# A change to a kernel

A Trainium2 kernel in raw Bass. Each change is traced through the code before it is run; then its result is given, and at the end why.

## The inputs

From the reference program:

~~~python
D_MODEL = 2048
BATCH = 1
SEQ = 128
DEPTH = 4
DEC_BATCH = 1
DEC_SEQ = 256
PAST_LEN = 128
GRID_W = 64
N_MIXERS = 3
N_A = (DEPTH + 2) // 3
N_B = (DEPTH + 1) // 3
N_C = DEPTH // 3
NORM_EPS = 1e-6
MLA_HEADS = 16
QK_NOPE = 128
QK_ROPE = 64
V_HEAD = 128
KV_LORA = 512
MLA_WIDTH = MLA_HEADS * V_HEAD
MLA_NQ = MLA_HEADS * (QK_NOPE + QK_ROPE)
MLA_IN = MLA_NQ + KV_LORA + QK_ROPE + MLA_WIDTH
ROPE_BASE = 10000.0
Q_BLOCK = 128
S5_WIDTH = D_MODEL
S5_GROUP = 16
S5_GROUPS = S5_WIDTH // S5_GROUP
S5_STATE = 64
DT_MIN = 1e-3
DT_MAX = 1e-1
GLA_HEADS = 4
GLA_DK = D_MODEL // 2 // GLA_HEADS
GLA_DV = D_MODEL // GLA_HEADS
GATE_RANK = 16
GATE_NORM = 16.0
GLA_CHUNK = 64
GLA_NK = GLA_HEADS * GLA_DK
GLA_NV = GLA_HEADS * GLA_DV
GLA_IN = 2 * GLA_NK + 2 * GLA_NV + 2 * GATE_RANK
kernel_name = "hybrid_diffusion_mla_s5_gla_step"
~~~

The reference program's inputs, by name, type and shape:

~~~text
x_prompt: float32 [1, 128, 2048]
x_sample: float32 [1, 256, 2048]
cache_mla_ckv: float32 [1, 2, 128, 512]
cache_mla_krope: float32 [1, 2, 128, 64]
state_s5: float32 [1, 1, 2, 128, 64, 2]
state_gla: float32 [1, 1, 2, 4, 256, 512]
c: float32 [1, 2048]
c_ctx: float32 [2048]
ada_w: float32 [4, 2048, 6144]
ada_b: float32 [4, 6144]
norm_pre: float32 [4, 2048]
norm_post: float32 [4, 2048]
mla_w_in: float32 [2, 2048, 5696]
mla_kv_norm: float32 [2, 512]
mla_w_ukv: float32 [2, 512, 4096]
mla_w_out: float32 [2, 2048, 2048]
s5_w_in: float32 [1, 2048, 4096]
s5_a_re: float32 [1, 2, 128, 64]
s5_a_im: float32 [1, 2, 128, 64]
s5_log_dt: float32 [1, 2, 128]
s5_b_re: float32 [1, 2, 128, 64, 16]
s5_b_im: float32 [1, 2, 128, 64, 16]
s5_c_re: float32 [1, 2, 128, 16, 64]
s5_c_im: float32 [1, 2, 128, 16, 64]
s5_d: float32 [1, 2048]
s5_w_glu: float32 [1, 2048, 2048]
s5_b_glu: float32 [1, 2048]
s5_w_out: float32 [1, 2048, 2048]
gla_w_in: float32 [1, 2048, 6176]
gla_w_g2: float32 [1, 2, 16, 1024]
gla_b_g: float32 [1, 2, 1024]
gla_norm: float32 [1, 512]
gla_w_out: float32 [1, 2048, 2048]
~~~

## The kernel

This version passes the check below. Parts that the changes do not touch are left out, as marked.

~~~python
from contextlib import ExitStack
import numpy as np
import concourse.bass as bass
from concourse import mybir
ALU = mybir.AluOpType
ACT = mybir.ActivationFunctionType
AX = mybir.AxisListType
F32 = mybir.dt.float32
U32 = mybir.dt.uint32
F32R = mybir.dt.float32r
P = 128
D = 2048
KT = D // P
CTX, LAT, PAST = 128, 256, 128
TOK = CTX + LAT
NT = TOK // P
COND = ((0, 0, CTX), (1, CTX, TOK))
TILE_COND = (0, 1, 1)
DEPTH = 4
EPS = 1e-6
GC = 512
HEADS, NOPE, ROPE, VH, LORA = 16, 128, 64, 128, 512
NQ = HEADS * (NOPE + ROPE)
KEYS = CTX + LAT + PAST
SM_SCALE = float(NOPE + ROPE) ** -0.5
ROPE_BASE, GRID_W = 10000.0, 64
SG, SC, SN, ST = 128, 16, 64, 8
SCH = TOK // ST
SCX = CTX // ST
GH, GDK, GDV, GRANK, GCH = 4, 256, 512, 16, 64
# ... lines 31 to 42 left out
    half = ROPE // 2
# ... lines 44 to 52 left out
        first = d % half < half // 2
# ... lines 54 to 81 left out
    at, n = {}, ADA_START
# ... lines 83 to 90 left out
def ring_order(layers):
    after_ = ada_after(layers)
    ring = [("ada", a, s) for a in range(ADA_START) for s in range(4)]
    for name, groups, _ in layer_jobs(layers):
        for g in range(groups):
            for s in range(4):
                ring.append((name, g, s))
                if (name, g) in after_:
                    ring.append(("ada", after_[name, g], s))
# ... lines 100 to 111 stand in the diff
    with ctx:
        def sb(name, shape, dt=F32):
            return ctx.enter_context(nc.sbuf_tensor(name, shape, dt))
        def sem(name):
            return ctx.enter_context(nc.semaphore(name))
        raw = sb("raw", [P, 4, 4, GC])
        with nc.sbuf_tensor("w_hi", [P, 2, 4, GC], F32R) as w_hi, nc.sbuf_tensor("w_lo", [P, 2, 4, GC], F32R) as w_lo:
            pass
        mrow = sb("mrow", [P, 8 * 2 * GC])
        ident = sb("ident", [P, P])
        vecs = sb("vecs", [P, 4, P])
        mod = sb("mod", [P, DEPTH, 48, 2])
        silu_pad = sb("silu_pad", [P, 2 * KT + 30])
        silu_c = silu_pad[:, 0:2 * KT].rearrange("p (k c) -> p k c", c=2)
        small = sb("small", [P, 64])
        arena = sb("arena", [P, ARENA])
        with nc.sbuf_tensor("hT_lo", [P, KT, TOK], F32R) as hT_lo, nc.sbuf_tensor("hT_hi", [P, KT, TOK], F32R) as hT_hi:
            pass
        scratch = sb("scratch", [P, 2 * KT * TOK])
        h32 = scratch[:, 0:KT * TOK].rearrange("p (a b) -> p a b", a=KT)
# ... lines 132 to 138 left out
        def nth(l):
            return sum(1 for m in layers if m < l and m % 3 == l % 3)
        def view(at, *shape):
            n = int(np.prod(shape))
            assert at + n <= ARENA, (at, shape)
            v = arena[:, at:at + n]
            if len(shape) == 2:
                return v.rearrange("p (a b) -> p a b", a=shape[0])
            if len(shape) == 3:
                return v.rearrange("p (a b c) -> p a b c", a=shape[0], b=shape[1])
            if len(shape) == 5:
                return v.rearrange("p (a b c d e) -> p a b c d e", a=shape[0], b=shape[1], c=shape[2], d=shape[3])
            if len(shape) == 4:
                return v.rearrange("p (a b c d) -> p a b c d", a=shape[0], b=shape[1], c=shape[2])
            return v
        banks = [ctx.enter_context(nc.psum_tensor(f"bank{i}", [P, 512], F32)) for i in range(8)]
# ... lines 155 to 162 left out
        h_ready = sem("h_ready")
        h_hi_ready = sem("h_hi_ready")
        sums_ready = sem("sums_ready")
        bank_taken = [sem(f"bank_taken{m}") for m in range(4)]
        stage_done = sem("stage_done")
# ... lines 168 to 173 left out
        stage_names = stage_list(layers)
        def after(name):
            return 3 * (stage_names.index(name) + 1)
# ... lines 177 to 179 left out
            def at(self, name):
                assert stage_names[self.n] == name, (stage_names[self.n], name)
                self.eng.drain().then_inc(stage_done, 1)
                self.n += 1
                self.eng.wait_ge(stage_done, 3 * self.n)
        def chunk(name, g, s):
            return DENSE[name, g, s]
        def taken_before(name, g, m):
            return sum(banks_used(k[0]) > m for k in groups_[:groups_.index((name, g))])
# ... lines 189 to 216 left out
        def load_job(sp, name, groups, weight, col0, cols=GC):
            load_parts(sp, name, weight, col0, cols, 0, 4 * groups)
        def load_parts(sp, name, weight, col0, cols, first, end):
            wv = weight.rearrange("(s k p) n -> s p k n", k=4, p=P)
# ... lines 221 to 229 stand in the diff
                        pe.wait_ge(bank_taken[m], taken_before(name, g, m))
                    if s == 0 and bank_wait:
                        bank_wait(m)
                    for k in range(4):
                        kt = 4 * s + k
                        first, last = kt == 0, kt == KT - 1
                        if tiles is not None:
                            width = tiles[m]
                            at = sum(tiles[:m])
                            for n, (wp, hp) in enumerate(((w_hi, hT_hi), (w_hi, hT_lo), (w_lo, hT_hi))):
                                mm = nc.tensor.matmul(banks[m][0:width, 0:TOK], wp[:, slot, k, at:at + width],
                                                      hp[:, kt, :], start=(first and n == 0), stop=(last and n == 2))
                        else:
                            for n, (hp, wp) in enumerate(((hT_hi, w_hi), (hT_hi, w_lo), (hT_lo, w_hi))):
                                mm = nc.tensor.matmul(banks[m][:, 0:cols], hp[:, kt, m * P:(m + 1) * P],
                                                      wp[:, slot, k, 0:cols],
                                                      start=(first and n == 0), stop=(last and n == 2))
                    if s == 3:
                        mm.then_inc(sums_ready, 1)
                if s < 3:
                    mm.then_inc(chunk_used, 1)
                if ahead:
                    ahead(s)
                if (name, g) in ADA_AFTER:
                    pe_ada_part(pe, ADA_AFTER[name, g], s)
                if between:
                    between(s)
        def pe_ada_part(pe, a, s):
# ... lines 258 to 260 left out
            for k in range(4):
                at = 2 * (4 * s + k)
                mm = nc.tensor.matmul(banks[4][32 * k:32 * k + 32, :], silu_pad[:, at:at + 32], raw_of("ada", a, s)[:, k, :],
# ... lines 264 to 268 left out
        def pe_ada_turn(pe, a):
            pe.wait_ge(ada_copied, a + 1)
            if a - 1 in ADA_READ:
                pe.wait_ge(ada_turned, a + ada_reads(a))
            for j in range(4):
                at = 8 * (a % ADA_LAYER) + 2 * j
                nc.tensor.matmul(banks[5][:, at:at + 2], ada_rows(a)[:, j * P:(j + 1) * P], ada_pick, start=True, stop=True)
            nc.tensor.drain().then_inc(ada_turned, 1)
# ... lines 277 to 327 left out
        def stream(eng, name, write=None, between=None, ahead=None):
            groups = [j[1] for j in jobs if j[0] == name][0]
            for g in range(groups):
                for s in range(1, 5):
                    if ahead:
                        ahead(g, s)
                    if s < 4:
                        split_chunk(eng, name, g, s)
                    else:
                        split_next(eng, name, g)
                    if s == 1 and eng == "act" and (name, g - 1) in ADA_AFTER:
                        act_ada(ADA_AFTER[name, g - 1])
                    if between:
                        between(g, s)
                if write:
                    write(g)
            if eng == "act" and (name, groups - 1) in ADA_AFTER:
                act_ada(ADA_AFTER[name, groups - 1])
        def bank_ready(eng, name, g, m):
            eng.wait_ge(sums_ready, SUMS[name, g] + m + 1)
# ... lines 348 to 353 stand in the diff
                h_splits[eng] += 1
                if eng == "act":
                    nc.scalar.activation(hT_hi[:, k, :], h32[:, k, :], ACT.Copy)
# ... lines 357 to 363 stand in the diff
               "norm_post": (1, 0), "gla_b_g": (1, 64), "ada0": (2, 0), "ada1": (3, 0)}
        rows_v = view(6656, 4, P)
        def vec(name, at=0, n=16):
# ... lines 367 to 386 left out
        v_sb = scratch[:, 10240:12288].rearrange("p (b t v) -> p b t v", b=2, t=4)
# ... lines 388 to 400 stand in the diff
        sm = small[:, 16:24]
        eps_c = small[:, 63:64]
# ... lines 403 to 416 left out
        G_scale = view(22752, KT, 2)
        INPUT_LOADS = 12
        rows_zero = sem("rows_zero")
        result_out = sem("result_out")
        MLA_LOADS = 7
        def pe_program(pe):
            st = Stages(nc.tensor)
            pe.wait_ge(inputs_in, 16 * INPUT_LOADS)
            for a in range(4):
                mm = nc.tensor.transpose(banks[0][:, a * P:(a + 1) * P], rows_v[:, a, :], ident[:, :])
            mm.then_inc(rows_turned, 1)
            pe.wait_ge(silu_ready, 1)
            for a in range(ADA_START):
                pe_ada(pe, a)
# ... lines 431 to 469 stand in the diff
                    if (g, s) == (4, 0):
                        pe_ada_turn(pe, 11)
                    pe_s5_ahead(pe, 4 * g + s)
                return step if l == 0 else None
# ... lines 474 to 480 stand in the diff
                group_sums(pe, f"gate{l}", g, [P] * 4, between=lambda s, g=g: pe_keys(pe, l, 4 * g + s))
# ... lines 482 to 484 left out
        def pe_keys(pe, l, n):
            base = nth(l)
# ... lines 487 to 557 left out
        heads_done = sem("heads_done")
# ... lines 559 to 576 left out
        def pe_attention(pe, st, l):
# ... lines 578 to 617 left out
            for h in range(HEADS):
# ... lines 619 to 634 left out
                pe.wait_ge(kv_copied, 2 * base + 4 * pair + 4)
                if h:
                    pe.wait_ge(heads_done, n)
                v_ = v_sb[:, pair % 2, :, hh * VH:(hh + 1) * VH]
                nc.tensor.matmul(banks[6][:, 0:CTX], v_[:, 0, :], pT[:, 0, 0:CTX], start=True, stop=True)
                for kk in range(3):
# ... lines 641 to 649 stand in the diff
            act.wait_ge(vecs_ready, 1)
# ... lines 651 to 654 left out
            for a in range(ADA_START):
                act_ada(a)
                act_s5_fills(act, a)
# ... lines 658 to 708 stand in the diff
                    bank_ready(nc.scalar, f"q{l}", g, m)
                    act_copy(qn[:, 2 * g + m, :], banks[m][:, 0:TOK])
# ... lines 711 to 714 left out
            def ahead(g, s):
                if l == 0:
                    act_s5_ahead(act, 4 * g + s - 1)
# ... lines 718 to 753 left out
            for h in range(HEADS):
# ... lines 755 to 758 left out
                act.wait_ge(probsT_ready, base + h + 1)
                act_copy(pT[:, 1:3, :], banks[4][:, :].rearrange("p (a b) -> p a b", a=2))
# ... lines 761 to 769 stand in the diff
            nc.vector.memset(silu_pad[:, 2 * KT:], 0.0)
# ... lines 771 to 779 left out
# ... lines 780 to 836 stand in the diff
                nc.vector.tensor_copy(qr[:, g, :], banks[2][:, 0:TOK])
                bank_free(nc.vector, 2)
# ... lines 839 to 890 left out
            for h in range(HEADS):
# ... lines 892 to 897 left out
                dve.wait_ge(probsT_ready, base + h + 1)
# ... lines 899 to 903 left out
# ... lines 904 to 913 stand in the diff
        g_gate = view(6144, GH, 2, 2, TOK)
        g_res = view(6144, KT, TOK)
# ... lines 916 to 937 left out
        x_back = sem("x_back")
# ... lines 939 to 962 left out
        g_gated = sem("g_gated")
        g_ctx_stored = sem("g_ctx_stored")
        def pe_gla(pe, st, l):
# ... lines 966 to 979 left out
            def after_unit(h):
                def wait(m):
                    if m < NT:
                        pe.wait_ge(g_o_normed, NT * h + m + 1)
                    else:
                        pe.wait_ge(g_sc_act, 2 * h + 2)
                return wait
            def turning(h):
                def between(s):
                    if s < 2:
# ... lines 990 to 996 stand in the diff
                group_sums(pe, f"va{l}", g, None)
            pe_unit(pe, l, 0)
            group_sums(pe, f"r0_{l}", 0, [P] * 4, bank_wait=after_unit(0))
            pe_unit(pe, l, 1)
            group_sums(pe, f"r1_{l}", 0, [P] * 4, bank_wait=after_unit(1), between=turning(0))
# ... lines 1002 to 1006 left out
            group_sums(pe, f"r2_{l}", 0, [P] * 4, bank_wait=after_unit(2))
            pe_unit(pe, l, 3)
            group_sums(pe, f"r3_{l}", 0, [P] * 4, bank_wait=after_unit(3), between=turning(2))
            for q in range(4):
# ... lines 1011 to 1019 stand in the diff
                pe.wait_ge(g_o_normed, NT * (h + 1))
                pe.wait_ge(g_sc_act, 2 * (h + 1))
                pe.wait_ge(g_sc_dve, 2 * (h + 1))
            if q >= 2:
                pe.wait_ge(g_gated, n - 1)
            for t in range(NT):
                mm = nc.tensor.transpose(banks[6 + q % 2][:, t * P:(t + 1) * P], g_o[h % 2][:, t, q * P:(q + 1) * P], ident[:, :])
# ... lines 1027 to 1086 left out
        def act_gla(act, st, l):
            def qk_write(name, which, h):
                def write(g):
                    if h:
                        act.wait_ge(g_o_turned, 4 * (h - 1))
                    for m in range(2):
                        bank_ready(nc.scalar, f"{name}{l}", g, m)
                        act_copy(g_qk[:, 0, which, m, :], banks[m][:, 0:TOK])
                        bank_free(nc.scalar, m)
                return write
            def v_write(name):
                def write(g):
                    for t in range(2):
                        bank_ready(nc.scalar, f"{name}{l}", g, t)
                        act_copy(g_v[:, g, t, :], banks[t][:, :])
                        bank_free(nc.scalar, t)
                return write
            def r_write(h):
                def write(g):
                    for m in range(4):
                        bank_ready(nc.scalar, f"r{h}_{l}", g, m)
                        nc.scalar.activation(g_res[:, 4 * h + m, :], banks[m][:, 0:TOK], ACT.Silu)
                        nc.scalar.drain().then_inc(g_r_ready, 1)
                        nc.scalar.drain().then_inc(bank_taken[m], 1)
# ... lines 1111 to 1131 left out
                def between(g, s):
                    if g == group and s == 2:
                        decays(h, 0)
                    if g == group and s == 3:
                        decays(h, 1)
# ... lines 1137 to 1159 left out
            act_unit(act, 2)
# ... lines 1161 to 1169 stand in the diff
                first, second = slice(d * GCH, (d + 1) * GCH), slice((1 - d) * GCH, (2 - d) * GCH)
# ... lines 1171 to 1174 left out
            act_copy(g_kdT, banks[3][:, :].rearrange("p (d n) -> p d n", d=2)).then_inc(g_kd_copied, 1)
# ... lines 1176 to 1184 left out
        def dve_gla(dve, st, l):
# ... lines 1186 to 1192 left out
                def write(g):
                    if h:
                        dve.wait_ge(g_o_turned, 4 * h)
                    for m in range(2, 4):
                        bank_ready(v, f"{name}{l}", g, m)
                        v.tensor_copy(g_qk[:, 1, which, m - 2, :], banks[m][:, 0:TOK])
                        bank_free(v, m)
                return write
            def v_write(name):
                def write(g):
                    bank_ready(v, f"{name}{l}", g, 2)
                    v.tensor_copy(g_v[:, g, 2, :], banks[2][:, :])
                    bank_free(v, 2)
# ... lines 1206 to 1277 left out
            def gate(h, half):
                for q in (2 * half, 2 * half + 1):
                    dve.wait_ge(g_o_turned, 4 * h + q + 1)
                    dve.wait_ge(g_r_ready, 4 * h + q + 1)
                    v.tensor_tensor(g_res[:, 4 * h + q, :], banks[6 + q % 2][:, 0:TOK], g_res[:, 4 * h + q, :], ALU.mult)\
                        .then_inc(g_gated, 1)
# ... lines 1284 to 1320 left out
            dve_unit(dve, 2)
# ... lines 1322 to 1335 stand in the diff
            for d in range(2):
# ... lines 1337 to 1350 left out
            for t in range(NT):
                dve.wait_ge(g_ssq_ready, NT * h + t + 1)
# ... lines 1353 to 1355 left out
                                       in1=g_gamma, op0=ALU.mult, op1=ALU.mult).then_inc(g_o_normed, 1)
# ... lines 1357 to 1370 stand in the diff
                nc.gpsimd.dma_start(g_w2[d * GRANK:(d + 1) * GRANK, d, :], w["gla_w_g2"][0, d]).then_inc(g_small, 16)
            nc.gpsimd.dma_start(g_mask, consts["gla_mask"]).then_inc(g_small, 16)
            nc.gpsimd.dma_start(g_edge, consts["gla_edge"]).then_inc(g_small, 16)
            nc.gpsimd.dma_start(g_gamma, w["gla_norm"][0:1, :].broadcast_to([P, GDV])).then_inc(g_small, 16)
# ... lines 1375 to 1393 left out
        first_junk = mrow[:, 4096:6144]
# ... lines 1395 to 1686 left out
        def dve_s5_out_weights(dve, hb):
# ... lines 1688 to 1700 left out
            for d in range(2):
# ... lines 1702 to 1704 left out
                last = v.scalar_tensor_tensor(out=im, in0=im, scalar=-1.0, in1=t[:, 0], op0=ALU.mult, op1=ALU.subtract)
# ... lines 1706 to 1789 left out
        SCE = SCH + 2
        s5_u = view(12800, SG, SCE)
        s5_z = view(12800, KT, TOK)
        s5_gate_back = view(6400, KT, TOK)
# ... lines 1794 to 1830 left out
# ... lines 1831 to 1837 stand in the diff
# ... lines 1838 to 1882 left out
# ... lines 1883 to 1889 stand in the diff
# ... lines 1890 to 1900 left out
            for half in range(2):
                for d in range(2):
                    for r in range(2):
                        at = 64 * d + 32 * half
# ... lines 1905 to 1918 stand in the diff
# ... lines 1919 to 1970 left out
        def act_s5(act, st, l):
# ... lines 1972 to 2004 left out
# ... lines 2005 to 2023 stand in the diff
# ... lines 2024 to 2059 left out
        def dve_s5(dve, st, l):
# ... lines 2061 to 2087 left out
            dve.wait_ge(state_turned, 1)
# ... lines 2089 to 2106 stand in the diff
            nc.gpsimd.dma_start(ident[:, :], consts["ident"]).then_inc(inputs_in, 16)
# ... lines 2108 to 2125 left out
            for l in layers:
# ... lines 2127 to 2132 left out
                    pool_mla(pool, l)
# ... lines 2134 to 2146 stand in the diff
            nc.gpsimd.dma_start(gamma, w["mla_kv_norm"][j:j + 1, :].broadcast_to([P, LORA])).then_inc(small_in, 16)
# ... lines 2148 to 2150 left out
            pool.wait_ge(kv_normed, nth(l) + 1)
# ... lines 2152 to 2155 left out
        def sp_program(sp):
# ... lines 2157 to 2159 left out
            for l in layers:
# ... lines 2161 to 2178 left out
                if l % 3 == 2:
                    w_in = w["gla_w_in"][j]
                    load_job(sp, f"glr{l}", 1, w_in, 2 * GH * GDK + 2 * D, 2 * GRANK)
                    for pair, name in enumerate("ab"):
                        load_job(sp, f"q{name}{l}", 1, w_in, pair * GC)
                        load_job(sp, f"k{name}{l}", 1, w_in, GH * GDK + pair * GC)
                        load_job(sp, f"v{name}{l}", 2, w_in, 2 * GH * GDK + 2 * pair * GC)
# ... lines 2186 to 2191 stand in the diff
        block.gpsimd(pool_program)
# ... lines 2193 to 2197 left out
_OUTS = [(1, CTX, D), (1, LAT, D), (1, 2, CTX, LORA), (1, 2, CTX, ROPE), (1, 1, 2, SG, SN, 2), (1, 1, 2, GH, GDK, GDV)]
# ... lines 2199 to 2206 left out
    outs = [nc.dram_tensor(f"out_{i}", shape, F32, kind="ExternalOutput").ap() for i, shape in enumerate(_OUTS)]
# ... lines 2208 to 2211 left out
~~~

## The check

Each version is built for the chip and then run in the instruction-level simulator with its race detector on. The run must end, and the outputs must be finite and agree with the reference within bounds. A version can fail by a data race, a semaphore race, a deadlock, NaN or inf, wrong values, a read of memory that it has not written, or a refusal by the build. The simulator fills memory that was never written with NaN and refuses most reads of bytes that still belong to an earlier tile.

## Change 1, to the kernel above

~~~diff
--- before.py
+++ after.py
@@ -100,12 +100,9 @@
     return ring
 def stage_list(layers):
     names = []
-    kinds = {0: ("attended", "split"),
-             1: ("projected", "gated_y", "glu", "split"), 2: ("attended", "split")}
     for l in layers:
-        names += [f"norm{l}.{s}" for s in ("stats", "scales", "scaled", "turned0", "copied0", "turned1", "copied1", "split")]
-        names += [f"mix{l}.{s}" for s in kinds[l % 3]]
-        names += [f"out{l}.{s}" for s in ("gate_copied", "projected", "stats", "rstd", "added")]
+        if l % 3 == 1:
+            names.append(f"mix{l}.projected")
     return names
 def build(nc, ins, outs, consts, layers=range(DEPTH)):
     ctx = ExitStack()
@@ -221,9 +218,11 @@
             for n in range(first, end):
                 g, s = n // 4, n % 4
                 load_part(sp, name, g, s, wv[s, :, :, col0 + g * cols:col0 + (g + 1) * cols], cols)
-        def group_sums(pe, name, g, tiles, cols=GC, bank_wait=None, between=None, ahead=None):
+        def group_sums(pe, name, g, tiles, cols=GC, bank_wait=None, between=None, ahead=None, inputs=None):
             for s in range(4):
                 pe.wait_ge(lo_ready, chunk(name, g, s) + 1)
+                if inputs:
+                    pe.wait_ge(h_lo_ready, h_quarter(inputs, s))
                 slot = chunk(name, g, s) % 2
                 for m in range(banks_used(name)):
                     if s == 0 and taken_before(name, g, m):
@@ -348,6 +347,10 @@
         def bank_free(eng, m):
             eng.drain().then_inc(bank_taken[m], 1)
         h_splits = {"act": 0, "dve": 0}
+        h_lo_ready = sem("h_lo_ready")
+        H_SETS = [f"{kind}{l}" for l in layers for kind in (("norm", "y", "mix") if l % 3 == 1 else ("norm", "mix"))]
+        def h_quarter(name, q):
+            return 4 * H_SETS.index(name) + q + 1
         def split_h(eng, quarters=range(4), h32=h32):
             for q in quarters:
                 k = slice(4 * q, 4 * q + 4)
@@ -357,7 +360,7 @@
                     nc.scalar.drain().then_inc(h_hi_ready, 1)
                 else:
                     nc.vector.wait_ge(h_hi_ready, h_splits[eng])
-                    nc.vector.tensor_tensor(hT_lo[:, k, :], h32[:, k, :], hT_hi[:, k, :], ALU.subtract)
+                    nc.vector.tensor_tensor(hT_lo[:, k, :], h32[:, k, :], hT_hi[:, k, :], ALU.subtract).then_inc(h_lo_ready, 1)
         def act_copy(out, in_):
             return nc.scalar.activation(out, in_, ACT.Copy)
         VEC = {"c_ctx": (0, 0), "c": (0, 16), "b_glu": (0, 32), "d": (0, 48), "norm_pre": (0, 64),
@@ -388,13 +391,25 @@
         o_sb = view(0, NT, D)
         gate_bc = view(6144, 2, D)
         sq_junk = view(10240, D)
-        xn = view(0, NT, D)
         G_small = view(12544, KT, 2)
         p_sb = view(tmp0 + 4096, 2, 3, LAT + PAST)
         pT = view(tmp0 + 6400, 4, LAT)
         ss = small[:, 0:3]
         ss_parts = small[:, 32:44].rearrange("p (t g) -> p t g", t=NT)
+        ss_rest = small[:, 24:27]
+        rs2 = small[:, 52:55]
+        root_diag = view(15360, NT, P)
         gates_ready = sem("gates_ready")
+        gate_spread = sem("gate_spread")
+        gate_taken = sem("gate_taken")
+        out_squared = sem("out_squared")
+        parts_ready = sem("parts_ready")
+        out_root_ready = sem("out_root_ready")
+        x_root_ready = sem("x_root_ready")
+        diag_ready = sem("diag_ready")
+        norm_turned = sem("norm_turned")
+        norm_taken = [sem("norm_taken_act"), sem("norm_taken_dve")]
+        glu_ready = sem("glu_ready")
         x_added = sem("x_added")
         rs = small[:, 3:6]
         mx = small[:, 8:16]
@@ -431,39 +446,48 @@
                 pe_s5_fills(pe, a)
             pe_ada_turn(pe, ADA_START - 1)
             for l in layers:
-                pe_norm(pe, st, l)
+                pe_norm(pe, l)
                 [pe_mla, pe_s5, pe_gla][l % 3](pe, st, l)
-                pe_out(pe, st, l)
-        def pe_norm(pe, st, l):
-            st.at(f"norm{l}.stats")
-            st.at(f"norm{l}.scales")
-            st.at(f"norm{l}.scaled")
-            for half in range(2):
-                for k in range(8 * half, 8 * half + 8):
-                    for t in range(NT):
-                        nc.tensor.transpose(banks[k % 8][:, t * P:(t + 1) * P], xn[:, t, k * P:(k + 1) * P],
-                                            ident[:, :])
-                st.at(f"norm{l}.turned{half}")
-                st.at(f"norm{l}.copied{half}")
-            st.at(f"norm{l}.split")
-        def pe_spread_gate(pe, l):
+                pe_out(pe, l)
+        def turned_tile(k, t):
+            return banks[k % 8][:, 384:512] if k >= 8 and t == 0 else banks[k % 8][:, t * P:(t + 1) * P]
+        def turned_latents(k):
+            return banks[k % 8][:, CTX:TOK]
+        def pe_norm(pe, l):
+            def turn(k, t):
+                return nc.tensor.matmul(turned_tile(k, t), x[:, t, k * P:(k + 1) * P], root_diag[:, t, :],
+                                        start=True, stop=True, skip_group_check=True)
+            for t in range(NT):
+                pe.wait_ge(diag_ready, NT * (parked(l) - 1) + t + 1)
+                for k in range(KT if t == 0 else 8):
+                    mm = turn(k, t)
+                    if t == NT - 1:
+                        mm.then_inc(norm_turned, 1)
+            for k in range(8, KT):
+                pe.wait_ge(norm_taken[k % 2], 8 * (parked(l) - 1) + (k - 8) // 2 + 1)
+                turn(k, 1)
+                turn(k, 2).then_inc(norm_turned, 1)
+        def first_banks(l):
+            def wait(m):
+                nc.tensor.wait_ge(norm_taken[m % 2], 8 * (parked(l) - 1) + 4 + m // 2 + 1)
+            return wait
+        def pe_spread_gate(pe, l, q):
             pe.wait_ge(gates_ready, parked(l))
             for c in range(2):
-                for k in range(KT):
-                    nc.tensor.matmul(banks[c * 4 + k // 4][:, (k % 4) * P:(k % 4 + 1) * P],
-                                     G_small[:, k, c:c + 1].broadcast_to([P, P]), ident[:, :],
-                                     start=True, stop=True)
-        def pe_out(pe, st, l):
-            st.at(f"out{l}.gate_copied")
-            def last_turned(s):
-                if l == 0 and s == 0:
-                    pe_ada_turn(pe, 23)
+                if q:
+                    pe.wait_ge(gate_taken, 8 * (parked(l) - 1) + 2 * q + c - 1)
+                for k in range(4 * q, 4 * q + 4):
+                    mm = nc.tensor.matmul(banks[6 + c][:, (k % 4) * P:(k % 4 + 1) * P],
+                                          G_small[:, k, c:c + 1].broadcast_to([P, P]), ident[:, :], start=True, stop=True)
+                mm.then_inc(gate_spread, 1)
+        def pe_out(pe, l):
             for g in range(4):
-                group_sums(pe, f"out{l}", g, None, between=last_turned if g == 3 else None)
-            st.at(f"out{l}.projected")
-            st.at(f"out{l}.stats")
-            st.at(f"out{l}.rstd")
-            st.at(f"out{l}.added")
+                def between(s, g=g):
+                    if g == 0:
+                        pe_spread_gate(pe, l, s)
+                    if (l, g, s) == (0, 3, 0):
+                        pe_ada_turn(pe, 23)
+                group_sums(pe, f"out{l}", g, None, between=between, inputs=f"mix{l}" if g == 0 else None)
         def pe_mla(pe, st, l):
             def ahead(g):
                 def step(s):
@@ -474,7 +498,8 @@
             def between(g):
                 return (lambda s: pe_s5_between(pe, 4 * g + s)) if l == 0 else None
             for g in range(8):
-                group_sums(pe, f"q{l}", g, [P] * 3, between=between(g), ahead=ahead(g))
+                group_sums(pe, f"q{l}", g, [P] * 3, bank_wait=first_banks(l) if g == 0 else None, between=between(g), ahead=ahead(g),
+                           inputs=f"norm{l}" if g == 0 else None)
             group_sums(pe, f"ckv{l}", 0, None, between=between(8), ahead=ahead(8))
             group_sums(pe, f"krope{l}", 0, [P])
             for g in range(4):
@@ -641,9 +666,6 @@
                     nc.tensor.matmul(banks[6][:, CTX:TOK], v_[:, 1 + kk, :], pT[:, 1 + kk, :],
                                      start=(kk == 0), stop=(kk == 2))
                 nc.tensor.drain().then_inc(heads_ready, 1)
-            st.at(f"mix{l}.attended")
-            pe_spread_gate(pe, l)
-            st.at(f"mix{l}.split")
         def act_program(act):
             st = Stages(nc.scalar)
             act.wait_ge(inputs_in, 16 * INPUT_LOADS)
@@ -658,51 +680,53 @@
                 if a == ADA_START - 2:
                     act.wait_ge(x_in, 32)
                     for t in range(NT):
-                        nc.scalar.activation(first_junk, x[:, t, :], ACT.Square, accum_out=ss[:, t:t + 1])
-                        nc.scalar.drain()
+                        act_root_of_x(act, t, first_junk)
             split_next("act", None, 0)
             for l in layers:
-                act_norm(act, st, l)
+                act_norm(act, l)
                 [act_mla, act_s5, act_gla][l % 3](act, st, l)
-                act_out(act, st, l)
-        def act_norm(act, st, l):
-            nc.scalar.activation(rs, ss, ACT.Sqrt, scale=1.0 / D, bias=eps_c)
-            st.at(f"norm{l}.stats")
-            st.at(f"norm{l}.scales")
-            st.at(f"norm{l}.scaled")
+                act_out(act, l)
+        def act_norm(act, l):
             if l == layers[0]:
                 act.wait_ge(bc_stored, 16)
-            for half in range(2):
-                st.at(f"norm{l}.turned{half}")
-                for k in range(8 * half, 8 * half + 8, 2):
-                    for c, a, b in COND:
-                        nc.scalar.activation(h32[:, k, a:b], banks[k % 8][:, a:b], ACT.Identity,
-                                             scale=G_scale[:, k, c:c + 1], bias=mod[:, l, k, c:c + 1])
-                st.at(f"norm{l}.copied{half}")
-                split_h("act", range(2 * half, 2 * half + 2))
-            st.at(f"norm{l}.split")
-        def act_out(act, st, l):
-            for b in range(0, 8, 2):
-                act_copy(gate_bc[:, b // 4, (b % 4) * 512:(b % 4 + 1) * 512], banks[b][:, :])
-            st.at(f"out{l}.gate_copied")
+            n = parked(l) - 1
+            for q in range(4):
+                for k in (4 * q, 4 * q + 2):
+                    act.wait_ge(norm_turned, KT * n + k + 1)
+                    nc.scalar.activation(h32[:, k, 0:CTX], turned_tile(k, 0), ACT.Identity,
+                                         scale=G_scale[:, k, 0:1], bias=mod[:, l, k, 0:1])
+                    nc.scalar.activation(h32[:, k, CTX:TOK], turned_latents(k), ACT.Identity,
+                                         scale=G_scale[:, k, 1:2], bias=mod[:, l, k, 1:2]).then_inc(norm_taken[0], 1)
+                act.wait_ge(norm_taken[1], 8 * n + 2 * q + 2)
+                split_h("act", [q])
+        def act_root_of_x(act, t, junk):
+            nc.scalar.activation(junk, x[:, t, :], ACT.Square, accum_out=ss[:, t:t + 1])
+            nc.scalar.drain()
+            nc.scalar.activation(rs2[:, t:t + 1], ss[:, t:t + 1], ACT.Sqrt, scale=1.0 / D, bias=eps_c).then_inc(x_root_ready, 1)
+        def act_out(act, l):
+            n = parked(l) - 1
+            nc.scalar.activation(small[:, 62:63], eps_c, ACT.Sqrt)
+            def x_root(t):
+                if l != layers[-1]:
+                    act.wait_ge(x_added, NT * n + t + 1)
+                    act_root_of_x(act, t, sq_junk)
             def write(g):
                 for t in range(NT):
                     bank_ready(nc.scalar, f"out{l}", g, t)
-                    act_copy(o_sb[:, t, g * GC:(g + 1) * GC], banks[t][:, :])
                     nc.scalar.activation(sq_junk[:, t * GC:(t + 1) * GC], banks[t][:, :], ACT.Square,
                                          accum_out=ss_parts[:, t, g:g + 1])
-                    bank_free(nc.scalar, t)
+                    nc.scalar.drain().then_inc(out_squared, 1)
+                    if g == 3:
+                        if t == 0:
+                            act.wait_ge(parts_ready, n + 1)
+                        nc.scalar.activation(rs[:, t:t + 1], ss_parts[:, t, 3:4], ACT.Sqrt, scale=1.0 / D,
+                                             bias=ss_rest[:, t:t + 1]).then_inc(out_root_ready, 1)
+                        if t == 1:
+                            x_root(0)
+                if g == 3:
+                    x_root(1)
+                    x_root(2)
             stream("act", f"out{l}", write)
-            st.at(f"out{l}.projected")
-            st.at(f"out{l}.stats")
-            nc.scalar.activation(rs, ss, ACT.Sqrt, scale=1.0 / D, bias=eps_c)
-            st.at(f"out{l}.rstd")
-            if l != layers[-1]:
-                for t in range(NT):
-                    act.wait_ge(x_added, NT * (parked(l) - 1) + t + 1)
-                    nc.scalar.activation(sq_junk, x[:, t, :], ACT.Square, accum_out=ss[:, t:t + 1])
-                    nc.scalar.drain()
-            st.at(f"out{l}.added")
         def act_mla(act, st, l):
             def q_write(g):
                 for m in range(2):
@@ -761,9 +785,8 @@
                 nc.scalar.drain().then_inc(probsT_copied, 1)
                 if h % 2 and h < 14:
                     split_pair("act", l, (h + 3) // 2)
-            st.at(f"mix{l}.attended")
+            act.wait_ge(heads_done, base + HEADS)
             split_h("act")
-            st.at(f"mix{l}.split")
         def dve_program(dve):
             st = Stages(nc.vector)
             nc.vector.memset(eps_c, EPS)
@@ -780,57 +803,79 @@
             dve_s5_fills(dve)
             dve_ada(7, ((0, 0, 32),))
             split_next("dve", None, 0)
+            dve_scales(layers[0])
+            for t in range(NT):
+                dve_diag(dve, 0, t)
             for l in layers:
-                dve_norm(dve, st, l)
+                dve_norm(dve, l)
                 [dve_mla, dve_s5, dve_gla][l % 3](dve, st, l)
-                dve_out(dve, st, l)
-        def dve_norm(dve, st, l):
-            st.at(f"norm{l}.stats")
-            nc.vector.reciprocal(rs, rs)
+                dve_out(dve, l)
+        def dve_scales(l):
             nc.vector.scalar_tensor_tensor(out=G_scale, in0=mod[:, l, 16:32, :], scalar=1.0,
                                            in1=vec("norm_pre", 16 * l).unsqueeze(2).broadcast_to([P, KT, 2]),
                                            op0=ALU.add, op1=ALU.mult)
-            st.at(f"norm{l}.scales")
-            for t in range(NT):
-                nc.vector.tensor_scalar(xn[:, t, :], x[:, t, :], rs[:, t:t + 1], None, ALU.mult)
-            st.at(f"norm{l}.scaled")
+        def dve_diag(dve, n, t):
+            v = nc.vector
+            dve.wait_ge(x_root_ready, NT * n + t + 1)
+            v.reciprocal(rs2[:, t:t + 1], rs2[:, t:t + 1])
+            v.drain()
+            v.tensor_scalar(root_diag[:, t, :], ident[:, :], rs2[:, t:t + 1], None, ALU.mult).then_inc(diag_ready, 1)
+        def dve_norm(dve, l):
+            n = parked(l) - 1
             if l == layers[0]:
                 dve.wait_ge(bc_stored, 16)
-            for half in range(2):
-                st.at(f"norm{l}.turned{half}")
-                for k in range(8 * half + 1, 8 * half + 8, 2):
-                    for c, a, b in COND:
-                        nc.vector.tensor_scalar(h32[:, k, a:b], banks[k % 8][:, a:b], G_scale[:, k, c:c + 1],
-                                                mod[:, l, k, c:c + 1], ALU.mult, ALU.add)
-                st.at(f"norm{l}.copied{half}")
-                split_h("dve", range(2 * half, 2 * half + 2))
-            st.at(f"norm{l}.split")
+            def take(k):
+                dve.wait_ge(norm_turned, KT * n + k + 1)
+                nc.vector.tensor_scalar(h32[:, k, 0:CTX], turned_tile(k, 0), G_scale[:, k, 0:1], mod[:, l, k, 0:1], ALU.mult, ALU.add)
+                nc.vector.tensor_scalar(h32[:, k, CTX:TOK], turned_latents(k), G_scale[:, k, 1:2], mod[:, l, k, 1:2],
+                                        ALU.mult, ALU.add).then_inc(norm_taken[1], 1)
+            for k in (1, 3, 5, 7):
+                take(k)
+            split_h("dve", [0])
+            for k in (9, 11):
+                take(k)
+            split_h("dve", [1])
+            for k in (13, 15):
+                take(k)
+            split_h("dve", [2, 3])
         def dve_gates(l):
             nc.vector.tensor_tensor(G_small, mod[:, l, 32:48, :],
                                     vec("norm_post", 16 * l).unsqueeze(2).broadcast_to([P, KT, 2]), ALU.mult)
             nc.vector.drain().then_inc(gates_ready, 1)
-        def dve_out(dve, st, l):
-            for b in range(1, 8, 2):
-                nc.vector.tensor_copy(gate_bc[:, b // 4, (b % 4) * 512:(b % 4 + 1) * 512], banks[b][:, :])
-            st.at(f"out{l}.gate_copied")
-            def last_read(g, s):
-                if l == 0 and g == 3 and s == 2:
+        def dve_out(dve, l):
+            v, n = nc.vector, parked(l) - 1
+            def between(g, s):
+                at = 4 * g + s - 2
+                if 0 <= at < 4:
+                    for c in range(2):
+                        dve.wait_ge(gate_spread, 8 * n + 2 * at + c + 1)
+                        v.tensor_copy(gate_bc[:, c, at * GC:(at + 1) * GC], banks[6 + c][:, :]).then_inc(gate_taken, 1)
+                if (l, g, s) == (0, 3, 2):
                     dve_ada(23, ((1, 36, 48),))
-            stream("dve", f"out{l}", None, last_read)
-            st.at(f"out{l}.projected")
-            nc.vector.reduce_sum(ss, ss_parts, AX.X)
-            st.at(f"out{l}.stats")
-            st.at(f"out{l}.rstd")
-            nc.vector.reciprocal(rs, rs)
-            nc.vector.drain()
-            dve.wait_ge(x_back, 16 * parked(l))
-            for t in range(NT):
-                nc.vector.scalar_tensor_tensor(out=o_sb[:, t, :], in0=o_sb[:, t, :], scalar=rs[:, t:t + 1],
-                                               in1=gate_bc[:, TILE_COND[t], :], op0=ALU.mult, op1=ALU.mult)
-                nc.vector.drain()
-                nc.vector.tensor_tensor(x[:, t, :], x[:, t, :], o_sb[:, t, :], ALU.add)
-                nc.vector.drain().then_inc(x_added, 1)
-            st.at(f"out{l}.added")
+                if (g, s) == (3, 3) and l != layers[-1]:
+                    dve_scales(l + 1)
+            def write(g):
+                for t in range(NT):
+                    dve.wait_ge(out_squared, 4 * NT * n + NT * g + t + 1)
+                    v.tensor_tensor(o_sb[:, t, g * GC:(g + 1) * GC], banks[t][:, :],
+                                    gate_bc[:, TILE_COND[t], g * GC:(g + 1) * GC], ALU.mult).then_inc(bank_taken[t], 1)
+                    if g == 3:
+                        dve.wait_ge(out_root_ready, NT * n + t + 1)
+                        v.reciprocal(rs[:, t:t + 1], rs[:, t:t + 1])
+                        if t == 0:
+                            dve.wait_ge(x_back, 16 * parked(l))
+                        v.drain()
+                        v.scalar_tensor_tensor(out=x[:, t, :], in0=o_sb[:, t, :], scalar=rs[:, t:t + 1], in1=x[:, t, :],
+                                               op0=ALU.mult, op1=ALU.add).then_inc(x_added, 1)
+                        if t and l != layers[-1]:
+                            dve_diag(dve, n + 1, t - 1)
+                if g == 2:
+                    v.reduce_sum(ss_rest, ss_parts[:, :, 0:3], AX.X)
+                    v.drain()
+                    v.tensor_scalar(ss_rest, ss_rest, 1.0 / D, EPS, ALU.mult, ALU.add).then_inc(parts_ready, 1)
+                if g == 3 and l != layers[-1]:
+                    dve_diag(dve, n + 1, 2)
+            stream("dve", f"out{l}", write, between)
         def dve_mla(dve, st, l):
             def q_write(g):
                 bank_ready(nc.vector, f"q{l}", g, 2)
@@ -904,10 +949,8 @@
                 if h % 2 and h < 14:
                     split_pair("dve", l, (h + 3) // 2)
             gate_head(HEADS - 1)
-            st.at(f"mix{l}.attended")
             dve_gates(l)
             split_h("dve")
-            st.at(f"mix{l}.split")
         g_qk = view(0, 2, 2, 2, TOK)
         g_o = [view(1536 * hh, NT, GDV) for hh in range(2)]
         g_v = view(3072, 2, NT, GDV)
@@ -990,7 +1033,7 @@
                         pe_turn_o(pe, h, 2 * s)
                         pe_turn_o(pe, h, 2 * s + 1)
                 return between
-            group_sums(pe, f"glr{l}", 0, [2 * GRANK])
+            group_sums(pe, f"glr{l}", 0, [2 * GRANK], bank_wait=first_banks(l), inputs=f"norm{l}")
             group_sums(pe, f"qa{l}", 0, [P] * 4, between=qa_between)
             group_sums(pe, f"ka{l}", 0, [P] * 4, between=ka_between)
             for g in range(2):
@@ -1011,9 +1054,6 @@
                 pe_turn_o(pe, 3, q)
             if l + 1 < DEPTH:
                 pe_ada_turn(pe, ADA_LAYER * (l + 2) - 1)
-            st.at(f"mix{l}.attended")
-            pe_spread_gate(pe, l)
-            st.at(f"mix{l}.split")
         def pe_turn_o(pe, h, q):
             n = 4 * h + q
             if q == 0:
@@ -1161,9 +1201,9 @@
             stream("act", f"r2_{l}", r_write(2), head_decays(3, 0))
             act_unit(act, 3)
             stream("act", f"r3_{l}", r_write(3))
-            st.at(f"mix{l}.attended")
-            split_h("act", h32=g_res)
-            st.at(f"mix{l}.split")
+            for q in range(4):
+                act.wait_ge(g_gated, 4 * q + 4)
+                split_h("act", [q], g_res)
         def act_unit(act, h):
             act.wait_ge(g_att_ready, h + 1)
             for d in range(2):
@@ -1322,14 +1362,14 @@
             stream("dve", f"r2_{l}", None, lambda g, s: prepare(3, s))
             dve_unit(dve, 3)
             stream("dve", f"r3_{l}", None, lambda g, s: gate(2, s - 1) if s < 3 else None)
-            for half in range(2):
-                gate(3, half)
+            split_h("dve", [0], g_res)
+            gate(3, 0)
+            split_h("dve", [1], g_res)
+            gate(3, 1)
             if l + 1 < DEPTH:
                 dve_ada(ADA_LAYER * (l + 2) - 1, ((l + 1, 0, 48),))
-            st.at(f"mix{l}.attended")
             dve_gates(l)
-            split_h("dve", h32=g_res)
-            st.at(f"mix{l}.split")
+            split_h("dve", [2, 3], g_res)
         def dve_unit(dve, h):
             v = nc.vector
             dve.wait_ge(g_att_ready, h + 1)
@@ -1357,14 +1397,15 @@
         def parked(l):
             return sum(1 for m in layers if m <= l)
         def park_x(pool, l):
-            pool.wait_ge(stage_done, after(f"norm{l}.stats"))
+            if l != layers[0]:
+                pool.wait_ge(x_added, NT * (parked(l) - 1))
             nc.gpsimd.dma_start(x_dram.rearrange("t p d -> p t d"), x).then_inc(x_saved, 16)
             pool.wait_ge(x_saved, 16 * parked(l))
         def fetch_x(pool, l):
-            pool.wait_ge(stage_done, after(f"mix{l}.split"))
+            pool.wait_ge(h_lo_ready, h_quarter(f"mix{l}", 3))
             nc.gpsimd.dma_start(x, x_dram.rearrange("t p d -> p t d")).then_inc(x_back, 16)
         def pool_gla(pool, l):
-            pool.wait_ge(stage_done, after(f"norm{l}.copied1"))
+            pool.wait_ge(h_lo_ready, h_quarter(f"norm{l}", 3))
             nc.gpsimd.memset(g_w2[0:2 * GRANK, :, :], 0.0).then_inc(g_w2_zero, 1)
             pool.wait_ge(g_w2_zero, 1)
             for d in range(2):
@@ -1831,7 +1872,7 @@
         state_copied = sem("state_copied")
         state_stored = sem("state_stored")
         def pool_s5(pool, l):
-            pool.wait_ge(stage_done, after(f"norm{l}.copied1"))
+            pool.wait_ge(h_lo_ready, h_quarter(f"norm{l}", 3))
             nc.gpsimd.dma_start(st_rows, w["state_s5"].rearrange("a b d (g h) n r -> (a b d g) (h n r)", h=2))\
                 .then_inc(h0_in, 16)
             nc.gpsimd.memset(s5_u[:, :, SCH:SCE], 0.0).then_inc(u_zero, 1)
@@ -1883,7 +1924,9 @@
         def pe_s5(pe, st, l):
             for name in ("u", "gate"):
                 for g in range(4):
-                    group_sums(pe, f"{name}{l}", g, [P] * 4)
+                    first = (name, g) == ("u", 0)
+                    group_sums(pe, f"{name}{l}", g, [P] * 4, bank_wait=first_banks(l) if first else None,
+                               inputs=f"norm{l}" if first else None)
             pe_ada_turn(pe, 31)
             st.at(f"mix{l}.projected")
             pe.wait_ge(h0_in, 16)
@@ -1905,14 +1948,10 @@
                         nc.tensor.matmul(banks[7][at:at + 32, r * P:(r + 1) * P], hs[half][:, 49 - d, d, r, :], ident[:, :],
                                          start=True, stop=True, skip_group_check=True)
             nc.tensor.drain().then_inc(state_turned, 1)
-            st.at(f"mix{l}.gated_y")
             for g in range(4):
-                group_sums(pe, f"glu{l}", g, [P] * 4)
+                group_sums(pe, f"glu{l}", g, [P] * 4, inputs=f"y{l}" if g == 0 else None)
             if l + 1 < DEPTH:
                 pe_ada_turn(pe, ADA_LAYER * (l + 2) - 1)
-            st.at(f"mix{l}.glu")
-            pe_spread_gate(pe, l)
-            st.at(f"mix{l}.split")
         def pe_contributions(pe, k):
             pe.wait_ge(wk_in[k % 4], 16 * (k // 4 + 1))
             if k >= 2:
@@ -2005,19 +2044,17 @@
             act_take_outputs(act, 15)
             nc.scalar.drain()
             split_h("act")
-            st.at(f"mix{l}.gated_y")
             def glu_write(g):
                 for m in range(4):
                     bank_ready(nc.scalar, f"glu{l}", g, m)
                     nc.scalar.activation(s5_z[:, 4 * g + m, :], banks[m][:, 0:TOK], ACT.Sigmoid,
                                          bias=vec("b_glu", 4 * g + m, 1))
                     bank_free(nc.scalar, m)
+                nc.scalar.drain().then_inc(glu_ready, 1)
             stream("act", f"glu{l}", glu_write)
-            st.at(f"mix{l}.glu")
             for q in range(4):
                 act.wait_ge(h_ready, 4 * nth(l) + q + 1)
-                split_h("act", [q])
-            st.at(f"mix{l}.split")
+                split_h("act", [q], s5_z)
         def act_take_outputs(act, k):
             act.wait_ge(y_turned, k + 1)
             nc.scalar.activation(h32[:, k, :].rearrange("p (c j) -> p j c", j=ST),
@@ -2089,18 +2126,16 @@
             v.tensor_copy(st_out.rearrange("p (n r) -> p r n", r=2), banks[7][:, 0:2 * P].rearrange("p (r n) -> p r n", r=2))
             v.drain().then_inc(state_copied, 1)
             split_h("dve")
-            st.at(f"mix{l}.gated_y")
-            stream("dve", f"glu{l}")
+            def gated(q):
+                dve.wait_ge(glu_ready, 4 * nth(l) + q + 1)
+                k = slice(4 * q, 4 * q + 4)
+                v.tensor_tensor(s5_z[:, k, :], s5_z[:, k, :], s5_gate_back[:, k, :], ALU.mult).then_inc(h_ready, 1)
+            stream("dve", f"glu{l}", None, lambda g, s: gated(g - 1) if g and s == 2 else None)
             if l + 1 < DEPTH:
                 dve_ada(ADA_LAYER * (l + 2) - 1, ((l + 1, 0, 48),))
-            st.at(f"mix{l}.glu")
+            gated(3)
             dve_gates(l)
-            for q in range(4):
-                k = slice(4 * q, 4 * q + 4)
-                v.tensor_tensor(h32[:, k, :], s5_z[:, k, :], s5_gate_back[:, k, :], ALU.mult)
-                v.drain().then_inc(h_ready, 1)
-            split_h("dve")
-            st.at(f"mix{l}.split")
+            split_h("dve", h32=s5_z)
         def pool_program(pool):
             xp = w["x_prompt"].rearrange("b t d -> (b t) d")
             xs = w["x_sample"].rearrange("b (a t) d -> (b t) a d", t=P)
@@ -2134,13 +2169,9 @@
                 if l % 3 == 2:
                     pool_gla(pool, l)
                 fetch_x(pool, l)
-            pool.wait_ge(stage_done, after(stage_names[-1]))
-            nc.gpsimd.dma_start(outs[0].rearrange("b t d -> (b t) d"), x[:, 0, :]).then_inc(result_out, 16)
-            nc.gpsimd.dma_start(outs[1].rearrange("b (a t) d -> (b t) a d", t=P), x[:, 1:3, :]).then_inc(result_out, 16)
-            pool.wait_ge(result_out, 32)
         def pool_mla(pool, l):
             j = l // 3
-            pool.wait_ge(stage_done, after(f"norm{l}.copied1"))
+            pool.wait_ge(h_lo_ready, h_quarter(f"norm{l}", 3))
             nc.gpsimd.dma_start(ckv_sb[:, 3, :], w["cache_mla_ckv"][0, j]).then_inc(small_in, 16)
             for d in range(2):
                 nc.gpsimd.dma_start(kr_sb[:, 3, d * ROPE:(d + 1) * ROPE], w["cache_mla_krope"][0, j]).then_inc(small_in, 16)
@@ -2186,6 +2217,11 @@
                         for h in (2 * pair, 2 * pair + 1):
                             load_job(sp, f"r{h}_{l}", 1, w_in, 2 * GH * GDK + D + h * GC)
                     load_job(sp, f"out{l}", 4, w["gla_w_out"][j], 0)
+            for t in range(NT):
+                sp.wait_ge(x_added, NT * (len(layers) - 1) + t + 1)
+                to = outs[0][0] if t == 0 else outs[1][0, (t - 1) * P:t * P, :]
+                nc.sync.dma_start(to, x[:, t, :]).then_inc(result_out, 16)
+            sp.wait_ge(result_out, 16 * NT)
         block.tensor(pe_program)
         block.scalar(act_program)
         block.vector(dve_program)
~~~

### Trace

**Step 1. Hunks in order.**
- `stage_list`: only `mix{l}.projected` survives.
- `group_sums`: new `inputs` wait on `h_lo_ready`.
- `split_h`: the DVE subtract increments `h_lo_ready`; `H_SETS`, `h_quarter` added.
- Views: `xn` gone; `ss_rest` = small 24:27, `rs2` = small 52:55, `root_diag` = arena 15360..15743; new semaphores.
- PE: norm becomes matmuls of `x` against `root_diag` into banks 0-7; the gate spread moves to banks 6 and 7 inside `out` group 0.
- ACT: roots of x per tile; `act_out` squares banks 0-2, no longer frees them, takes roots, calls `x_root`.
- DVE: `dve_scales`, `dve_diag`, banks taken in `dve_norm`; `dve_out` reads banks 0-2, frees them, updates `x`, makes the next diagonals.
- MLA, GLA, S5: barriers removed; splits read `g_res` and `s5_z`; `glu_ready` added.
- Pool: waits changed from `stage_done`; output DMAs move to SP, per tile.

**Step 2. `h_lo_ready` counts.** `H_SETS` is norm0, mix0, norm1, y1, mix1, norm2, mix2, norm3, mix3. Each set gets four DVE subtracts: `dve_norm` splits [0], [1], [2,3]; GLA splits [0], [1], [2,3]; S5 makes two whole splits. So `h_quarter("norm0", 0)` = 1, `h_quarter("y1", 0)` = 13, `h_quarter("mix3", 3)` = 36. DVE is the only incrementer, and the increment rides on the engine instruction, which the Trainium skill's PSUM page says fires on completion. The counts agree.

**Step 3. Does the GLA split order deadlock?** ACT quarter q waits `g_gated, 4 * q + 4`. DVE has gated heads 0 to 2 (12 increments) by the end of the r3 stream, so quarters 0, 1 and 2 can be split by ACT. DVE runs `[0]`, `gate(3, 0)`, `[1]`, `gate(3, 1)`, reaching 16, and only then `[2, 3]`. PE's spread needs `gates_ready`, which `dve_gates` raises before `[2, 3]`. No cycle shows.

**Step 4. Gate spread.** PE for q = 0 writes banks 6 and 7 after `gates_ready`. For q = 1, c = 0 on the first layer it waits `gate_taken` >= 1, for c = 1 >= 2, and DVE increments once per bank copy. DVE copies at (g, s) = (0,2), (0,3), (0,4), (1,1), so all four quarters of `gate_bc` exist before column block 3 is used. Quarter q is copied before `write(q)`: write(0) follows (0,4). This orders.

**Step 5. Arena reuse.** `s5_z` spans 12800..18943 and covers `root_diag`. The next diagonals are written in `out` group 3, and group 0 already waited for the last mix split, so readers of `s5_z` are finished. `sq_junk` (10240..12287) overlaps `g_res`, but ACT writes it only after `bank_ready` for `out` group 0. The startup use of 15360 lies in left-out lines.

**Step 6. `out` roots.** Is `ss_rest` ready before its use as bias? ACT in group 3, t = 0, waits `parts_ready, n + 1`; DVE raises it in `write(2)` after `reduce_sum` and a drain. Sqrt takes ssq3/D + (sum of parts 0-2)/D + EPS, the intended value. `rs` is waited for through `out_root_ready`, inverted, drained, then used. The arithmetic holds.

**Step 7. Norm within one layer.** In the first pass PE writes, for t = 0, k = 0..7 at columns 0:128 and k = 8..15 at columns 384:512 of banks 0-7. Then t = 1, 2 for k = 0..7. With n = 0, ACT takes k = 0 at `norm_turned` >= 1. PE's k = 8 waits `norm_taken[0]` >= 1 before writing columns 128:384 of bank 0; k = 15 waits `norm_taken[1]` >= 4. Second use of each bank follows its first reader. Inside the norm the banks are ordered.

**Step 8. Entry to the next norm, the removed barrier `out{l}.added`.** The old code held PE until all engines had finished `out`. What now holds PE off banks 0-2? The old-layer readers, at l = 0, n = 0, g = 3, on ACT:
- t = 0: Square of bank 0, root.
- t = 1: Square of bank 1, root, then `if t == 1: x_root(0)`, which waits `x_added` >= 1 and raises `x_root_ready` to 4.
- t = 2: Square of `banks[2][:, :]`.

On DVE in `write(3)`:
- t = 0: reads bank 0, updates x tile 0, `x_added` = 1.
- t = 1: reads bank 1, updates x tile 1, then `if t and l != layers[-1]: dve_diag(dve, n + 1, t - 1)`, which is `dve_diag(dve, 1, 0)`. It waits `x_root_ready` >= 4 and raises `diag_ready` to 4.
- t = 2: only now waits `out_squared` for bank 2 and reads `banks[2][:, :]`.

**Step 9. PE's side.** After the last matmul of `out0` group 3 (and nothing further in `pe_out`), PE enters `pe_norm(pe, 1)`. `parked(1)` is 2, so its first wait is `diag_ready >= NT * 1 + 0 + 1 = 4`. That is exactly the count reached in step 8 before DVE's t = 2 turn. Then `for k in range(KT if t == 0 else 8)` issues k = 0, 1, 2: `turned_tile(2, 0)` is `banks[2][:, 0:128]`, written with `start=True`. k = 10 writes `banks[2][:, 384:512]` in the same pass.

Could `bank_taken[2]` stand between? `pe_norm` contains only waits on `diag_ready` and, for k >= 8 in the second loop, `norm_taken`. The `bank_taken` waits sit in `group_sums`, reached after the norm. `first_banks` also comes later.

Could sums ordering cover it? `sums_ready` orders readers after PE, not PE after readers. Could DVE queue order cover it? The bank 2 read follows the diagonal in DVE's queue, so the signal cannot vouch for it. ACT's bank 2 Square likewise follows `x_root(0)`. Neither reader is ordered before PE's write.

**Step 10. Consequence.** PE needs two earlier matmuls after `diag_ready`; DVE must take its waits and read 512 columns in the same interval. The accesses overlap or invert: PE's write to bank 2 is unordered with DVE's read of group 3, tile 2. If PE lands first, columns 0:128 and 384:512 of that sum are lost. The Trainium skill's PSUM page also makes same bank and quadrant use by two engines an error, so this is a bank conflict besides. Banks 0 and 1 are safe: their reads precede the diagonal in DVE's order, with drains between.

**Step 11. Remaining places.** In `q0` group 0 the ada part after s = 0 may write bank 4 while ACT still has to take k = 12 from it: `inputs` guarantees only quarter 0 there, and `first_banks` covers only the banks that the group uses. Lines 258-260 are left out, so this stays possible. `park_x` for the first layer now waits for nothing printed after the x load; a wait on `x_in` may sit in left-out pool lines. SP's outputs wait `x_added` per tile, which DVE raises on the update itself; that is ordered.

**Step 12. Weighing.** The bank 2 overlap rests wholly on printed lines, exists on every schedule, and arises at the first layer boundary. No deadlock precedes it in the printed lines. The two doubts of step 11 would be races too and would come earlier. The forecast is a data race on PSUM bank 2 between PE's first norm tiles and the last `out` readers.

Verdict before the run: it fails with a data race (chance of passing: 7 in 100).

### Result

The version failed with a data race.

~~~text
RaceCondition: Single-core race (core 0)
READ(scratch) without proper synchronization with prior op WRITE(scratch) which is Activation instruction #39, but this READ is only synchronized with Activation instructions through #38.
Prior Instruction I-18379 : ACT Activation wait:S[norm_turned]>=1 out=[dt.float32@scratch_set:[[12288, 128], [1, 128]]] in=[dt.float32@bank0_set:[[512, 128], [1, 128]], dt.float32@mod_set:[[384, 128], [1, 1]], dt.float32@arena_set+22752:[[22816, 128], [1, 1]], 0] func=ActivationFunctionType.Identity 
Current Instruction I-18385 : ACT Activation wait:S[norm_taken_dve]>=2 out=[dt.float32r@hT_hi_set:[[6144, 128], [1, 1536]]] in=[dt.float32@scratch_set:[[12288, 128], [1, 1536]], 0, 1, 0] func=ActivationFunctionType.Copy 
~~~

## Trying a fix

The message names two ACT instructions: I-18379 (#39) writes `h32[:, 0, 0:CTX]`, and I-18385 reads quarter 0 of scratch for `hT_hi`, synchronized with ACT only through #38. In `act_norm` the split waits for `norm_taken[1]`, raised by DVE for its odd tiles; ACT's own even tiles have no wait. The removed `st.at(f"norm{l}.copied{half}")` supplied a drain. ACT needs one before `split_h`; the DVE subtract is then covered through `h_hi_ready`. The other lost barriers are mended as well: PE enters the next norm without `bank_taken[2]` (steps 8 to 10), the first group's side work can reach bank 4 before its tile is taken (step 11), and the first `park_x` has no printed wait for `x_in`.

~~~diff
--- before.py
+++ after.py
@@ -248,4 +248,7 @@
                 if s < 3:
                     mm.then_inc(chunk_used, 1)
+                if s == 0 and inputs and inputs.startswith("norm"):
+                    for taken in norm_taken:
+                        pe.wait_ge(taken, 8 * parked(int(inputs[4:])))
                 if ahead:
                     ahead(s)
@@ -458,4 +461,7 @@
                 return nc.tensor.matmul(turned_tile(k, t), x[:, t, k * P:(k + 1) * P], root_diag[:, t, :],
                                         start=True, stop=True, skip_group_check=True)
+            if l != layers[0]:
+                for m in range(NT):
+                    pe.wait_ge(bank_taken[m], taken_before(f"out{l - 1}", 3, m) + 1)
             for t in range(NT):
                 pe.wait_ge(diag_ready, NT * (parked(l) - 1) + t + 1)
@@ -698,4 +704,5 @@
                     nc.scalar.activation(h32[:, k, CTX:TOK], turned_latents(k), ACT.Identity,
                                          scale=G_scale[:, k, 1:2], bias=mod[:, l, k, 1:2]).then_inc(norm_taken[0], 1)
+                nc.scalar.drain()
                 act.wait_ge(norm_taken[1], 8 * n + 2 * q + 2)
                 split_h("act", [q])
@@ -1400,4 +1407,6 @@
             if l != layers[0]:
                 pool.wait_ge(x_added, NT * (parked(l) - 1))
+            else:
+                pool.wait_ge(x_in, 32)
             nc.gpsimd.dma_start(x_dram.rearrange("t p d -> p t d"), x).then_inc(x_saved, 16)
             pool.wait_ge(x_saved, 16 * parked(l))
~~~

The drain completes ACT's four writes of a quarter before the split reads them. Each `bank_taken` wait equals the number of groups up to `out` group 3 that use that bank, and DVE raises it without PE's help. The `norm_taken` totals reach 8 per layer with no further PE work, so no cycle arises. The remaining risk is large: many barriers are gone, and a left-out reader or alias in MLA, S5 or GLA may have relied on one. Chance of passing: 64 in 100.

The patched version passed the check.

The run confirms the patched version on the simulator, not on a chip. The drain cures the fault, though "ACT needs one" is too strong: a wait on `norm_taken[0]` would serve. No hunk was tested alone. PE now holds all norm tiles for `bank_taken[0]` to `[2]`, giving up the early tiles of banks 3 to 7. The `norm_taken` hunk rests partly on left-out lines, and the `x_in` hunk guesses at them.

## Why change 1 failed

On an engine other than PE, issue order does not order a read after that engine's own write; the message applies this rule to two ACT instructions. Before the change, `at` drained the engine and then waited on `stage_done` between copy and split. The Trainium skill's PSUM page says that a drain waits for the engine to go fully idle.

Harm on a chip is unclear. The vector page measures stale same-engine reads; here only the last latent write directly precedes the read.

The trace in hindsight. The trace forecast the right kind of failure, a data race, from a wrong cause. Step 12 decided it: "The forecast is a data race on PSUM bank 2" is false for the reported race, which is on `scratch` in layer 0's norm. Step 7 checked the banks and passed over `split_h` reading ACT's own `h32` writes.

Steps 8 to 10 recount correctly, but no run showed that race: the first run stopped before the first layer boundary, and the patched version waits for `bank_taken` there. Step 11's bank 4 doubt rested partly on left-out lines, and the patched version closes it with the `norm_taken` totals. Its `park_x` doubt rested on left-out lines too; no run reported such a race, and the pass does not show that the added `x_in` wait was needed.

To carry over. When a stage barrier that drains every engine is replaced by point-to-point waits, check each engine's reads of its own earlier writes: a wait on the other engine's counter does not by itself cover them; it does if that engine had waited for those writes before it raised the counter.
